# A change to a kernel

A Trainium2 kernel in raw Bass. Each change is traced through the code before it is run; then its result is given, and at the end why.

## The inputs

From the reference program:

~~~python
D_MODEL = 2048
BATCH = 1
SEQ = 512
DEPTH = 1
DEC_BATCH = 8
DEC_SEQ = 1
PAST_LEN = 2048
PAGE_SIZE = 128
HEAD_DIM = 64
D_RWKV = D_MODEL // 2
D_ATT = D_MODEL - D_RWKV
D_MIX = D_RWKV + D_ATT
N_RWKV_HEADS = D_RWKV // HEAD_DIM
N_ATT_HEADS = D_ATT // HEAD_DIM
LORA_W = 96
LORA_A = 96
SHIFT_W = 3 * D_RWKV + LORA_W + LORA_A
D_IN = SHIFT_W + D_RWKV + 4 * D_ATT
DIL_PATTERNS = ((128, 1), (512, 4), (2048, 16))
WIN_MAX = max(w for w, _ in DIL_PATTERNS)
BLK = 128
RMS_EPS = 1e-6
GN_EPS = 64e-5
L2_EPS = 1e-12
kernel_name = 'rwkv7_dilated_swa_parallel_heads_step'
_drawn_inputs = setup_inputs
def setup_inputs(seed: int = 0) -> dict:
    key = jax.random.key(seed)
    ks = jax.random.split(key, 24)
    f32 = jnp.float32
    buf = min(WIN_MAX, PAST_LEN)
    nrm = lambda k, shape, s: s * jax.random.normal(k, shape, f32)
    return {
        'x_prompt': nrm(ks[0], (BATCH, SEQ, D_MODEL), 1.0),
        'x_sample': nrm(ks[1], (DEC_BATCH, DEC_SEQ, D_MODEL), 1.0),
        'state_wkv': nrm(ks[2], (DEC_BATCH, N_RWKV_HEADS, HEAD_DIM, HEAD_DIM), 0.3),
        'state_shift': nrm(ks[3], (DEC_BATCH, SHIFT_W), 1.0),
        'cache_k_win': nrm(ks[4], (DEC_BATCH, buf, N_ATT_HEADS, HEAD_DIM), 1.0),
        'cache_v_win': nrm(ks[5], (DEC_BATCH, buf, N_ATT_HEADS, HEAD_DIM), 1.0),
        'norm_w': 1.0 + nrm(ks[6], (D_MODEL,), 0.05),
        'w_in': nrm(ks[7], (D_MODEL, D_IN), D_MODEL ** -0.5),
        'mu_shift': jax.random.uniform(ks[8], (SHIFT_W,), f32, 0.0, 1.0),
        'w0': jax.random.uniform(ks[9], (D_RWKV,), f32, -2.5, 0.5),
        'w_up': nrm(ks[10], (LORA_W, D_RWKV), 0.5 * LORA_W ** -0.5),
        'a0': nrm(ks[11], (D_RWKV,), 0.5),
        'a_up': nrm(ks[12], (LORA_A, D_RWKV), 0.5 * LORA_A ** -0.5),
        'k_k': 0.85 + nrm(ks[13], (D_RWKV,), 0.05),
        'k_a': 1.0 + nrm(ks[14], (D_RWKV,), 0.05),
        'r_k': nrm(ks[15], (N_RWKV_HEADS, HEAD_DIM), 0.1),
        'gn_w': 1.0 + nrm(ks[16], (D_RWKV,), 0.05),
        'gn_b': nrm(ks[17], (D_RWKV,), 0.05),
        'q_norm': 1.0 + nrm(ks[18], (HEAD_DIM,), 0.05),
        'k_norm': 1.0 + nrm(ks[19], (HEAD_DIM,), 0.05),
        'w_out': nrm(ks[20], (D_MIX, D_MODEL), D_MIX ** -0.5),
    }
def setup_inputs(seed=0):
    import zlib
    import numpy as np
    out = dict(_drawn_inputs(seed))
    spreads = {}
    factors = {'k_k': 3.301, 'gn_w': 2.974, 'gn_b': 3.022, 'q_norm': 8.0}
    for name, (base, spread) in spreads.items():
        noise = np.random.default_rng([zlib.crc32(name.encode()), seed]).standard_normal(out[name].shape)
        drawn = base * np.exp(spread * noise) if base else spread * noise
        out[name] = __import__('jax').numpy.asarray(drawn.astype(out[name].dtype))
    for name, factor in factors.items():
        out[name] = (out[name] * factor).astype(out[name].dtype)
    return out
~~~

## The kernel

This version passes the check below. Parts that the changes do not touch are left out, as marked.

~~~python
from contextlib import ExitStack
import numpy as np
import concourse.bass as bass
from concourse import mybir
from concourse.alu_op_type import AluOpType as ALU
ACT = mybir.ActivationFunctionType
F32 = mybir.dt.float32
F32R = mybir.dt.float32r
D = 2048
T = 512
NB = 8
TT = T + NB
HT = TT // 2
HD = 64
DR = D // 2
# ... lines 16 to 23 left out
C = 128
NC = T // C
MID = C // 2 - 1
LEVELS = 7
# ... lines 28 to 43 left out
def multiplicity(dist):
    dist = np.asarray(dist)
    ok = dist >= 0
    return ((ok & (dist <= 128)).astype(np.float32) + (ok & (dist % 4 == 0) & (dist <= 512))
            + (ok & (dist % 16 == 0) & (dist <= 2048))).astype(np.float32)
def constants():
    p = np.arange(128)[:, None]
    f = np.arange(128)[None, :]
    out = {}
    out["ident"] = (p == f)
# ... lines 54 to 63 stand in the diff
    out["place"] = p % 16 == np.arange(16)[None, :]
    out["gather"] = p // 16 == np.arange(NB)[None, :]
    ca = {k: np.ascontiguousarray(v, dtype=np.float32) for k, v in out.items()}
    slopes = 2.0 ** (-8.0 * np.arange(1, NH + 1) / NH)
    dist = (T - 128) + p - np.arange(T)[None, :]
    mult = multiplicity(dist)
# ... lines 70 to 79 left out
    at, n = {}, 0
    for k, v in table.items():
        at[k] = (n, n + v.shape[1])
        n += v.shape[1]
    return at, n
AT_A, NCA = layout(CONST_A)
AT_B, NCB = layout(CONST_B)
class Steps:
    def __init__(self, names, ahead=True):
        self.first = len(names) if ahead else 0
        self.names = names
        self.n = len(names)
        self.index = {k: j for j, k in enumerate(names)}
        assert len(self.index) == self.n
        self.turn = 0
    def at(self, i, name):
        return i * self.n + (self.first + self.index[name] + 1)
    def start(self, i):
        return i * self.n + self.first
    def one(self, name):
        assert self.names[self.turn % self.n] == name, (self.names[self.turn % self.n], name)
        self.turn += 1
        return 1
class Arena:
    def __init__(self, base, size):
        self.base, self.size, self.pos = base, size, 0
    def take(self, *shape):
        n = int(np.prod(shape))
        a = self.base[:, self.pos:self.pos + n]
        self.pos += n
        assert self.pos <= self.size, (self.pos, self.size)
        if len(shape) == 2:
            a = a.rearrange("p (a b) -> p a b", a=shape[0])
        elif len(shape) == 3:
            a = a.rearrange("p (a b c) -> p a b c", a=shape[0], b=shape[1])
        return a
# ... lines 116 to 123 stand in the diff
JS = [(h, b) for b in range(QB) for h in range(2)]
BEHIND_B = {"ssum": 6, "tokv": 2, "stok": 2, "qb": 14,
            **{f"s{b}": (4, 2, 2, 2)[b] for b in range(QB)},
# ... lines 127 to 135 left out
    out, at = {}, 0
# ... lines 137 to 140 left out
def build(nc, x_prompt, x_sample, state_wkv, state_shift, cache_k, cache_v, norm_w, w_in, mu_shift,
# ... lines 142 to 156 left out
    with ExitStack() as ctx:
# ... lines 158 to 166 left out
        CA = sb("CA", [128, NCA])
# ... lines 168 to 171 left out
        AREN = sb("AREN", [128, ARENA_N])
        ACC = [ctx.enter_context(nc.psum_tensor(f"acc{j}", [128, 2, 512], F32)) for j in range(2)]
        HB = ctx.enter_context(nc.psum_tensor("head_banks", [128, 4, 512], F32))
        ca = {k: CA[:, a:b] for k, (a, b) in AT_A.items()}
        ident, blk, blkmean = ca["ident"], ca["blk"], ca["blkmean"]
        def bc(a, n):
            return a.unsqueeze(1).to_broadcast([a.shape[0], n, a.shape[1]])
# ... lines 179 to 186 left out
        a_pe, a_act, a_dve, a_pool = sem("a_pe"), sem("a_act"), sem("a_dve"), sem("a_pool")
        b_pe, b_act, b_dve, b_pool = sem("b_pe"), sem("b_act"), sem("b_dve"), sem("b_pool")
        c_pe, c_act, c_dve, c_pool = sem("c_pe"), sem("c_act"), sem("c_dve"), sem("c_pool")
        s_passed = sem("waits_passed")
# ... lines 191 to 196 left out
        s_sst, o_sst = sem("sample_state_landed"), sem("sample_state_out")
# ... lines 198 to 222 left out
        GR = aa.take(NC, 8, C)
        NN = aa.take(2 * NC, C)
        RHS, U, S = aa.take(2, 128), aa.take(NC, 128), aa.take(NC, 128)
# ... lines 226 to 228 left out
        RV = aa.take(6, HD)
        V8, SA8, Y8 = aa.take(8), aa.take(8), aa.take(8)
        early = aa.pos
        SGW, KSQ, SSM, RN = aa.take(TT), aa.take(TT), aa.take(TT), aa.take(TT)
        LS, LC = aa.take(T), aa.take(NC, C + 1)
        E1, E2 = aa.take(NC, C + 1), aa.take(NC, C + 1)
# ... lines 235 to 243 stand in the diff
        Y, YC, YSQ = GBF[:, 0:TT], GBF[:, TT:2 * TT], GBF[:, 2 * TT:3 * TT]
        MIXO = BT
        lo = Arena(AREN, ARENA_N)
# ... lines 247 to 251 left out
        SL, SSL, QW = ba.take(2), ba.take(1), ba.take(2)
# ... lines 253 to 265 left out
        BTB = ba.take(2, T)
# ... lines 267 to 278 left out
        PE_P = Steps(["rows", "shift", *[f"x{k}" for k in range(KT)], "ltail"], ahead=False)
        ACT_P = Steps([*[f"{s}{t}" for t in (4, 0, 1, 2, 3) for s in ("sq", "ln", "rs")],
                       *[f"hi{k}" for k in range(KT)], "tanh", "ltail"], ahead=False)
        DVE_P = Steps(["zrow", "bias", "xn4", "xn0", "xn1", "xn2", "xn3", "rows", "shift",
                       *[f"lo{k}" for k in range(KT)],
# ... lines 284 to 308 stand in the diff
                        + [f"t{2 * b}", f"t{2 * b + 1}", f"o{b}"]]
        PE_B = Steps(["ssum", "tokk", "tokv", "stok", "qb", *seq, "sct", "pwt", "av", "avt"])
        ACT_B = Steps(["ln", "rn", "tokk", "tokv", "stok", "sgg", "ex0", "ex1",
                       *[x for j in range(nj) for x in [f"tp{j}"] + two_on("ex", j)], "sex", "pwc", "avc"])
        DVE_B = Steps(["kn", "qn", "sl", "gate",
# ... lines 314 to 316 left out
        POOL_B = Steps(["bt", "bts"])
# ... lines 318 to 330 left out
        def round_half(act, g, k, M=128):
# ... lines 332 to 334 left out
            act.activation(WH[:, k % 2, :, 0:M], WR[:, k % 4, :, 0:M], ACT.Copy).then_inc(s_hi, 1)
        def rest_half(pool, g, k, M=128):
# ... lines 337 to 340 left out
            pool.tensor_tensor(WL[:, k % 2, :, 0:M], WR[:, k % 4, :, 0:M],
                               WH[:, k % 2, :, 0:M].bitcast(F32), ALU.subtract).then_inc(s_lo, 1)
# ... lines 343 to 356 left out
        def evacuate(act, g, t, dst, M=128, at=None):
            act.wait_ge(s_half, g * 4 + (2 * t + 2 if at is None else at + 1))
            act.activation(dst, ACC[t % 2][0:M, :, 0:HT], ACT.Copy).then_inc(s_evac, 1)
# ... lines 360 to 364 left out
        def act_feed(act, span, g, name, dst, ahead=True):
# ... lines 366 to 374 left out
        def half_of(a, l, which):
            m = 2 ** l
# ... lines 377 to 385 stand in the diff
        block = ctx.enter_context(nc.Block())
        HBF = HB[:, :, :].rearrange("p a b -> p (a b)")
# ... lines 388 to 391 left out
        def w_half(off, i, k):
            cols = w_view[:, :, off:off + DR].rearrange("p t (i c) -> p t i c", i=PAIRS)
            return cols[:, 8 * (k % 2):8 * (k % 2) + 8, i, :]
        @block.sync
        def _(sp):
# ... lines 397 to 414 left out
            for s, n in ((o_tail, 32), (o_state, 32), (o_mix, 16), (o_sst, 16), (o_k, 16), (o_v, 16), (o_skv, 32),
                         (s_krow, 16), (s_vrow, 16), (c_dve, 2), (c_pe, 2), (o_y[0], 32), (o_y[1], 32)):
                sp.sem_inc(s, n)
# ... lines 418 to 422 left out
            def lora_up(i):
                if not isinstance(i, int) or i > 0:
                    sp.wait_ge(a_pe, PE_A.at(i - 1, "lora"))
# ... lines 426 to 434 left out
            def states_out(i):
                sp.wait_ge(a_dve, DVE_A.at(i, "ry"))
                sp.dma_start(half_t(wkv_s)[i], S1).then_inc(o_sst, 16)
# ... lines 438 to 455 left out
            def caches(i):
                if not isinstance(i, int) or i > 0:
                    sp.wait_ge(b_dve, DVE_B.at(i - 1, "pr2"))
                for n, (dst, view, s) in enumerate(((KC, kc_view, s_kc), (VC, vc_view, s_vc))):
                    if n == 1 and (not isinstance(i, int) or i > 0):
                        sp.wait_ge(b_pe, PE_B.at(i - 1, "av"))
                    cols = view.rearrange("s b (i c) -> s b i c", i=PAIRS)
                    sp.dma_start(dst[:, 0, :, :], cols[WIN - 128:WIN, :, i, :]).then_inc(s, 16)
                    sp.dma_start(dst[0:96, 1, :, :], cols[WIN - 512:WIN - 128:4, :, i, :]).then_inc(s, 16)
                    sp.dma_start(dst[0:96, 2, :, :], cols[0:WIN - 512:16, :, i, :]).then_inc(s, 16)
# ... lines 466 to 488 left out
            def x_again(m, t):
                cols = xp.rearrange("p t (m u c) -> p t m u c", u=2, c=128)
                scol = xs.rearrange("b (m u c) -> b m u c", u=2, c=128)
                sp.wait_ge(c_dve, done(0, m, 2))
                sp.dma_start(XR[:, t, :, :], cols[:, :, m, t, :]).then_inc(s_xr[t], 16)
# ... lines 494 to 496 left out
            for q, (a, b, pairs) in enumerate(((0, KT // 2, 0), (KT // 2, KT - 1, PAIRS - 1), (KT - 1, KT, PAIRS))):
                sp.wait_ge(o_mix, done(0, PAIRS + pairs, 16))
# ... lines 499 to 510 left out
        def _(pool):
            pool.sem_inc(a_pool, POOL_A.n)
            pool.sem_inc(b_pool, POOL_B.n)
# ... lines 514 to 517 left out
            def pair_a(i, g, ahead=True):
                def feed(name):
                    pool_feed(pool, span_a, g, name, ahead)
                pool.wait_ge(a_act, ACT_A.at(i, "sgg"))
# ... lines 522 to 542 stand in the diff
            pair_a(PAIRS - 1, group_b(0))
            def pair_b(i, g, ahead=True, fill=True):
                def feed(name):
                    if fill:
                        pool_feed(pool, span_b, g, name, ahead)
                feed("ssum")
                pool.wait_ge(b_dve, DVE_B.at(i, "sl"))
                pool.sem_inc(s_passed, 1)
                pool.wait_ge(s_cb, 16)
                for h in range(2):
                    bt = pool.tensor_scalar(BTB[:, h, :], cb["dist"], SL[:, h:h + 1], 1.0, ALU.mult, ALU.mult)
                bt.then_inc(b_pool, POOL_B.one("bt"))
# ... lines 555 to 562 left out
            for k in range(KT):
                pool.wait_ge(c_act, ACT_CP.at(0, f"hi{k}"))
                pool.tensor_tensor(XL[:, k, :], XL[:, k, :].bitcast(F32), XH[:, k, :].bitcast(F32),
                                   ALU.subtract).then_inc(c_pool, 1)
# ... lines 567 to 572 left out
        def _(pe):
            pe.sem_inc(a_pe, PE_A.n)
            pe.sem_inc(b_pe, PE_B.n)
            pe.wait_ge(s_const, 16)
            pe.wait_ge(s_rows, 16 * N_ROWS)
            pe.transpose(HB[:, 0, 0:ROWS], ROWT[0:ROWS, :], ident[0:ROWS, 0:ROWS]).then_inc(p_pe, PE_P.one("rows"))
# ... lines 579 to 612 left out
            def pair_a(i, g):
                def fill(name):
                    pe_fill(pe, span_a, g, name)
                def step(mm, name):
# ... lines 617 to 624 left out
                mm.then_inc(a_pe, PE_A.one("lora"))
# ... lines 626 to 629 left out
                mm.then_inc(a_pe, PE_A.one("kk"))
# ... lines 631 to 633 left out
                mm.then_inc(a_pe, PE_A.one("tail"))
                fill("tail")
                pe.wait_ge(a_dve, DVE_A.at(i, "prod"))
                pe.wait_ge(a_act, ACT_A.at(i, "tail"))
                for hf in range(2):
                    mm = pe.matmul(HB[:, 2 + hf, 0:HT], blk, T1[:, hf * HT:(hf + 1) * HT], start=True, stop=True)
                mm.then_inc(a_pe, PE_A.one("bonus"))
# ... lines 641 to 646 left out
                mm.then_inc(a_pe, PE_A.one("vec"))
# ... lines 648 to 669 left out
                pe.wait_ge(a_act, ACT_A.at(i, "vec"))
                grams(1, (0, 1))
                pe.wait_ge(a_dve, DVE_A.at(i, "g01"))
                grams(2, (2, 3))
                pe.wait_ge(a_dve, DVE_A.at(i, "g11"))
                transposed_n(0, 0, "nn01")
                pe.wait_ge(a_dve, DVE_A.at(i, "g20"))
                grams(3, (1, 2))
                pe.wait_ge(a_act, ACT_A.at(i, "nn01"))
                by_token("tokb", 0, BT)
                pe.wait_ge(a_dve, DVE_A.at(i, "g30"))
                by_token("tokk", 1, KTL)
                pe.wait_ge(a_dve, DVE_A.at(i, "g31"))
                by_token("tokv", 2, M3[:, 2])
                transposed_n(2, 3, "nn23")
                pe.wait_ge(a_act, ACT_A.at(i, "tokb"))
                for h in range(2):
                    mm = pe.matmul(HB[:, 0, 0:6 * HD], ca["spread"][0:NB, 128 * h:128 * (h + 1)],
                                   VEC[0:NB, :, HD * h:HD * (h + 1)], start=(h == 0), stop=(h == 1))
# ... lines 689 to 749 stand in the diff
                    if c:
                        pe.matmul(HB[:, 3, 0:128], AR[:, c, 0, :], S[:, c - 1, :], start=True, stop=False,
                                  skip_group_check=True)
                    for h in range(2):
                        cols = slice(HD * h, HD * (h + 1))
                        mm = pe.matmul(HB[:, 3, cols], GR[:, c, 4 * h + 2, :], TOKV[:, c, cols], start=(c == 0 and h == 0),
                                       stop=True, skip_group_check=True)
                    mm.then_inc(a_pe, PE_A.one(f"rhs{c}"))
                    fill(f"rhs{c}")
                    pe.wait_ge(a_act, ACT_A.at(i, f"rhs{c}"))
                    if c:
# ... lines 761 to 767 stand in the diff
                    pe.wait_ge(a_act, ACT_A.at(i, f"u{c}"))
                    if c:
                        pe.matmul(HB[:, 2, 0:128], ident, S[:, c - 1, :], start=True, stop=False)
# ... lines 771 to 777 left out
                    for h in range(2):
                        cols = slice(HD * h, HD * (h + 1))
# ... lines 780 to 809 left out
            def pair_b(i, g, last_one=False):
                def fill(name):
                    if not last_one:
                        pe_fill(pe, span_b, g, name)
                    elif name in BEHIND_LAST:
                        for n in BEHIND_LAST[name]:
                            mix_unit(n)
# ... lines 817 to 828 left out
                mm.then_inc(b_pe, PE_B.one("tokk"))
# ... lines 830 to 852 left out
                for b in range(QB):
# ... lines 854 to 864 left out
                    for t in range(b + 1):
                        for h in range(2):
                            cols = slice(HD * h, HD * (h + 1))
# ... lines 868 to 931 left out
        def _(act):
# ... lines 933 to 963 left out
            for k in range(1, 8):
# ... lines 965 to 969 left out
                if k == 3:
                    act.wait_ge(p_dve, DVE_P.at(0, "lmix"))
                    act.activation(TW[0:LORA, :], ML[0:LORA, 0, :], ACT.Tanh)
                    act.activation(AD[0:LORA, :], ML[0:LORA, 1, :], ACT.Copy).then_inc(p_act, ACT_P.one("tanh"))
                if k == 6:
                    act.wait_ge(p_pe, PE_P.at(0, "ltail"))
                    act.activation(LTAIL[0:NB + 1, :, :], HB[0:NB + 1, 0, 0:2 * LORA].rearrange("p (a b) -> p a b", a=2),
                                   ACT.Copy).then_inc(p_act, ACT_P.one("ltail"))
# ... lines 978 to 983 left out
            def pair_a(i, g, z_next):
                def feed(name):
                    act_feed(act, span_a, g, name, z_next)
# ... lines 987 to 989 left out
                act.wait_ge(a_pe, PE_A.at(i, "lora"))
# ... lines 991 to 1008 left out
                act.activation(DCS, SGW[:, T:TT], ACT.Exp, scale=-DEC).then_inc(a_act, ACT_A.one("dcs"))
                act.wait_ge(a_pe, PE_A.at(i, "tail"))
                act.wait_ge(o_tail, done(0, i, 32))
                act.activation(TAIL[0:NB + 1, :, :].rearrange("p a b -> p (a b)"), HB[0:NB + 1, 2, 0:384], ACT.Copy)\
                   .then_inc(a_act, ACT_A.one("tail"))
                act.wait_ge(a_act, ACT_A.at(i, "tail"))
# ... lines 1015 to 1019 left out
                act.wait_ge(a_pe, PE_A.at(i, "vec"))
                act.activation(VEC[0:NB, :, :].rearrange("p a b -> p (a b)"), HBF[0:NB, 0:768], ACT.Copy)\
                   .then_inc(a_act, ACT_A.one("vec"))
# ... lines 1023 to 1029 left out
                for name, bank, dst in (("tokb", 0, TOKB), ("tokk", 1, TOKK), ("tokv", 2, TOKV), ("nn23", 3, NN[:, 4:8, :])):
                    act.wait_ge(a_pe, PE_A.at(i, name))
                    act.activation(dst.rearrange("p a b -> p (a b)"), HB[:, bank, :], ACT.Copy)\
                       .then_inc(a_act, ACT_A.one(name))
                    feed(name)
                act.wait_ge(a_pe, PE_A.at(i, "bcast"))
# ... lines 1036 to 1053 stand in the diff
                    feed(f"rhs{c}")
                    act.wait_ge(a_pe, PE_A.at(i, f"u{c}"))
                    act.activation(U[:, c, :], HB[:, 0, 0:128], ACT.Copy, scale=-1.0).then_inc(a_act, ACT_A.one(f"u{c}"))
                    feed(f"u{c}")
                    feed(f"s{c}")
                    feed(f"y{c}")
                act.wait_ge(a_pe, PE_A.at(i, "st"))
                act.wait_ge(o_state, done(0, i, 32))
                act.activation(ST, HB[:, 3, 0:128], ACT.Copy).then_inc(a_act, ACT_A.one("st"))
                act.activation(Y[:, T:TT], HB[:, 3, 128:128 + NB], ACT.Copy)
                act.activation(Y[:, 0:T], HB[:, 1, :], ACT.Copy).then_inc(a_act, ACT_A.one("y"))
# ... lines 1065 to 1080 left out
            def next_a(i):
                def dst(s):
                    if s == 0:
                        act.wait_ge(a_pool, POOL_A.at(i, "gate"))
                        act.wait_ge(a_pe, PE_A.at(i, "tail"))
# ... lines 1086 to 1102 left out
            def mix_tile(k):
                act.wait_ge(s_mt[0 if k < KT // 2 else 1 if k < KT - 1 else 2], 16)
                act.activation(XH[:, k, :], XL[:, k, :].bitcast(F32), ACT.Copy).then_inc(c_act, ACT_CP.one(f"hi{k}"))
            def pair_b(i, g, fills=True):
                def dst(s):
                    if s == 0:
                        act.wait_ge(b_dve, DVE_B.at(i, "gate"))
                        act.wait_ge(b_pe, PE_B.at(i, "stok"))
                    return two(ZB[:, s, :])
                def feed(name):
                    if fills:
                        act_feed(act, span_b, g, name, dst, ahead=True)
# ... lines 1115 to 1239 left out
        def _(dve):
            dve.sem_inc(a_dve, DVE_A.n)
            dve.sem_inc(b_dve, DVE_B.n)
# ... lines 1243 to 1246 left out
            dve.memset(BIAS[:, 2:3], 0.5 * LNS * float(np.log(2.0))).then_inc(p_dve, DVE_P.one("bias"))
# ... lines 1248 to 1258 left out
            for k in range(KT):
                dve.wait_ge(p_act, ACT_P.at(0, f"hi{k}"))
                dve.scalar_tensor_tensor(out=XL[:, k, :], in0=HBF[:, 1024 * (k % 2):1024 * (k % 2) + TT],
                                         scalar=PT[:, ROW_NW + k:ROW_NW + k + 1], in1=XH[:, k, :].bitcast(F32),
                                         op0=ALU.mult, op1=ALU.subtract).then_inc(p_dve, DVE_P.one(f"lo{k}"))
# ... lines 1264 to 1298 left out
            def pair_a(i, next_shift=True):
                def after(name):
                    dve.wait_ge(a_dve, DVE_A.at(i, name))
                dve.wait_ge(a_dve, DVE_A.start(i))
                dve.tensor_copy(PGN, par_view[:, i, NPV - 2:NPV]).then_inc(a_dve, DVE_A.one("gnp"))
                dve.wait_ge(a_pe, PE_A.at(i, "kk"))
                dve.tensor_scalar(two(SSM), HB[:, 0:2, 0:HT], L2_EPS * L2_EPS, None, ALU.max)\
# ... lines 1306 to 1311 stand in the diff
                scan.then_inc(a_dve, DVE_A.one("scan"))
                after("scan")
                lsc = LS.rearrange("p (c t) -> p c t", c=NC)
                dve.tensor_tensor(LC[:, :, 1:C + 1], lsc, lsc[:, :, MID:MID + 1].to_broadcast([128, NC, C]), ALU.subtract)\
# ... lines 1316 to 1318 left out
                after("lc0")
                dve.tensor_copy(GL[:, NC - 1:NC], LC[:, NC - 1, C:C + 1]).then_inc(a_dve, DVE_A.one("gl0"))
# ... lines 1321 to 1327 stand in the diff
                   .then_inc(a_dve, DVE_A.one("kp"))
                after("kp")
# ... lines 1330 to 1332 left out
                dve.scalar_tensor_tensor(out=KK, in0=M3[:, 1], scalar=P_["k_k"], in1=RN, op0=ALU.mult, op1=ALU.mult)\
                   .then_inc(a_dve, DVE_A.one("kk"))
                after("kk")
                dve.wait_ge(a_act, ACT_A.at(i, "e1"))
                dve.tensor_tensor(AR[:, :, 0, :], by_chunk(KK), E1[:, :, 0:C], ALU.mult).then_inc(a_dve, DVE_A.one("at"))
# ... lines 1338 to 1341 left out
                dve.wait_ge(o_mix, done(0, i, 16))
                dve.wait_ge(a_act, ACT_A.at(i, "e2"))
                dve.tensor_tensor(by_chunk(BT), by_chunk(KKA), E2[:, :, 1:C + 1], ALU.mult).then_inc(a_dve, DVE_A.one("bt"))
                dve.tensor_tensor(by_chunk(KTL), by_chunk(KP), E2[:, :, 1:C + 1], ALU.mult).then_inc(a_dve, DVE_A.one("kt"))
                dve.wait_ge(a_pe, PE_A.at(i, "bonus"))
                dve.tensor_tensor(two(BON), HB[:, 2:4, 0:HT], two(M3[:, 2]), ALU.mult).then_inc(a_dve, DVE_A.one("bon"))
                causal = ca["causal"].rearrange("p (k t) -> p k t", k=2).unsqueeze(1).to_broadcast([128, 2, 2, C])
                def masked(c, h, bank):
                    dve.wait_ge(a_pe, PE_A.at(i, f"g{c}{h}"))
# ... lines 1351 to 1393 stand in the diff
                                             op0=ALU.mult, op1=ALU.mult)\
                       .then_inc(a_dve, DVE_A.one(f"s{c}"))
                r, w, kq, v, kk, kka = (RV[:, j, :] for j in range(6))
                row = lambda a: a.unsqueeze(1).to_broadcast([128, 8, HD])
                col = lambda a: a.unsqueeze(2).to_broadcast([128, 8, HD])
# ... lines 1399 to 1408 left out
                dve.tensor_tensor(PX, S0, row(kk), ALU.mult).then_inc(a_dve, DVE_A.one("p1"))
                after("p1")
                dve.tensor_reduce(SA8, PX, mybir.AxisListType.X, ALU.add).then_inc(a_dve, DVE_A.one("sa"))
# ... lines 1412 to 1416 left out
                dve.tensor_tensor(S1, S1, PX, ALU.subtract).then_inc(a_dve, DVE_A.one("sb"))
# ... lines 1418 to 1425 left out
                dve.tensor_reduce(Y8, PX, mybir.AxisListType.X, ALU.add).then_inc(a_dve, DVE_A.one("ry"))
                after("ry")
                dve.tensor_tensor(PXF[:, 0:128].rearrange("p (j v) -> p j v", v=8),
                                  ca["place"].unsqueeze(2).to_broadcast([128, 16, 8]),
                                  Y8.unsqueeze(1).to_broadcast([128, 16, 8]), ALU.mult).then_inc(a_dve, DVE_A.one("ye"))
                state(3)
                dve.wait_ge(a_pe, PE_A.at(i, "mean"))
                dve.tensor_tensor(two(YC), two(Y), HB[:, 0:2, 0:HT], ALU.subtract).then_inc(a_dve, DVE_A.one("yc"))
# ... lines 1434 to 1442 left out
                dve.wait_ge(a_pool, POOL_A.at(i, "gate"))
# ... lines 1444 to 1451 left out
            dve.wait_ge(o_sst, done(0, PAIRS, 16))
            dve.wait_ge(o_state, done(0, PAIRS, 32))
            dve.wait_ge(o_tail, done(0, PAIRS, 32))
# ... lines 1455 to 1457 left out
            def pair_b(i):
                def after(name):
                    dve.wait_ge(b_dve, DVE_B.at(i, name))
# ... lines 1461 to 1474 left out
                dve.tensor_tensor(GGB, GGB, ZB[:, 3, :], ALU.mult).then_inc(b_dve, DVE_B.one("gate"))
# ... lines 1476 to 1508 left out
                    dve.tensor_tensor_reduce(out=PP[:, j % 2, 0:n], in0=EE[:, j % 2, 0:n], in1=cb["mult"][:, T - n:T],
                                             scale=1.0, scalar=0.0, op0=ALU.mult, op1=ALU.add,
                                             accum_out=ZS[:, j:j + 1]).then_inc(b_dve, DVE_B.one(f"pm{j}"))
# ... lines 1512 to 1573 left out
~~~

## The check

Each version is built for the chip and then run in the instruction-level simulator with its race detector on. The run must end, and the outputs must be finite and agree with the reference within bounds. A version can fail by a data race, a semaphore race, a deadlock, NaN or inf, wrong values, a read of memory that it has not written, or a refusal by the build. The simulator fills memory that was never written with NaN and refuses most reads of bytes that still belong to an earlier tile.

## Change 1, to the kernel above

~~~diff
--- before.py
+++ after.py
@@ -54,10 +54,14 @@
     out["blk"] = (p // HD == f // HD)
     out["blkmean"] = (p // HD == f // HD) / HD
     out["causal"] = np.concatenate([p < f, p <= f], axis=1)
+    q = np.arange(64)[:, None]
+    g = np.arange(64)[None, :]
+    both = lambda a: np.concatenate([a, a], axis=0)
+    out["ident64"] = both(q == g)
     for lv in range(LEVELS - 1):
         m = 2 ** lv
-        out[f"lev{lv}"] = (p // (2 * m) == f // (2 * m)) & (p % (2 * m) >= m) & (f % (2 * m) < m)
-    out["lev0t"] = out["lev0"].T
+        out[f"lev{lv}t"] = both((q // (2 * m) == g // (2 * m)) & (q % (2 * m) < m) & (g % (2 * m) >= m))
+    out["lev0"] = both((q // 2 == g // 2) & (q % 2 > g % 2))
     out["ones"] = np.ones((128, C))
     out["spread"] = np.concatenate([(p == f // 16) & (f // 8 % 2 == h) for h in range(2)], axis=1)
     out["group"] = p % 8 == np.arange(8)[None, :]
@@ -116,8 +120,8 @@
 LV = range(1, LEVELS)
 GRAMS = ("g00", "g01", "g10", "g11", "g20", "g21", "nn01", "g30", "g31")
 UNITS = 4 * KT
-BEHIND_A = {"lora": 4, "kk": 3, "tail": 5, "bonus": 6, "vec": 1, "g21": 1, "tokb": 3, "nn23": 1, "bcast": 10,
-            **{f"qt{l}": 1 for l in LV if l < LEVELS - 1}, "qt6b": 1, "dx6b": 1,
+BEHIND_A = {"lora": 4, "kk": 3, "tail": 6, "bonus": 8, "vec": 2, "g21": 1, "tokb": 3, "nn23": 2, "bcast": 6,
+            "qt6b": 1, "dx6b": 1,
             **{f"{s}{c}": 1 for c in range(NC) for s in ("rhs", "u", "s")},
             **{f"y{c}": 1 for c in range(NC)}, "st": 2, "mean": 3}
 QB = T // 128
@@ -235,9 +239,9 @@
         KP, KK, KKA, T1 = aa.take(TT), aa.take(TT), aa.take(TT), aa.take(TT)
         late = Arena(AREN, ARENA_N)
         late.pos = early
-        NM = [late.take(8, C), late.take(8, C)]
-        X, XT, QT = late.take(8, C), late.take(8, C), late.take(8, C)
+        X, XT, QT = late.take(8, 64), late.take(8, 64), late.take(8, 64)
         PX, S1 = late.take(8, HD), late.take(8, HD)
+        XTF = late.take(8, C)
         assert late.pos <= aa.pos
         PXF = PX.rearrange("p a b -> p (a b)")
         GBF = GR.rearrange("p a b c -> p (a b c)")
@@ -284,25 +288,27 @@
                        "lz", "ldiff", "lds", "lmix"], ahead=False)
         last = LEVELS - 1
         PE_A = Steps(["lora", "kk", "tail", "bonus", "vec", *GRAMS, "tokb", "tokk", "tokv", "nn23", "bcast",
-                      *[f"{s}{l}" for l in LV if l < last for s in ("qt", "dy", "dx")],
+                      *[x for l in LV if l < last
+                        for x in (f"qt{l}a", f"qt{l}b", f"dy{l}a", f"dx{l}a", f"dy{l}b", f"dx{l}b")],
                       *[f"{s}{last}{h}" for s in ("qt", "dx") for h in "ab"],
                       *[f"{s}{c}" for c in range(NC) for s in ("rhs", "u", "s", "y")],
                       "st", "mean", "var"])
         ACT_A = Steps(["ksq", "sgw", "sga", "sgg", "ln", "rn", "e1", "e2", "g", "dcs", "tail", "vec",
                        "nn01", "tokb", "tokk", "tokv", "nn23", "rv",
-                       *[f"qt{l}" for l in LV],
+                       "fa", "q6b", "fb",
                        *[f"{s}{c}" for c in range(NC) for s in ("rhs", "u")],
                        "st", "y", "ysq", "yln", "yrs"])
         DVE_M = Steps(["par", "dsh", "dss", "mix"], ahead=False)
         DVE_A = Steps(["gnp", "ssm", "scan", "lcm", "lc0", "gl0", "gl", "t1", "kp", "prod",
                        "kk", "at", "kka", "rt", "bt", "kt", "bon",
-                       "g00", "g01", "g10", "g11", "g20", "g21", "xma", "xa", "xtma", "xta",
-                       "g30", "g31", "xmb", "xb", "xtmb", "xtb",
-                       *[f"{s}{l}" for l in LV if l < last for s in ("qt", "xt", "x")],
-                       *[f"{s}{last}" for s in ("qt", "xa", "xb")],
+                       "g00", "g01", "g10", "g11", "g20", "g21", "xtma", "xt0a", "g30", "g31", "xma", "x0a",
+                       "xtmb", "xt0b", "xmb", "x0b",
+                       *[x for l in LV if l < last
+                         for x in (f"q{l}a", f"q{l}b", f"xt{l}a", f"x{l}a", f"xt{l}b", f"x{l}b")],
+                       "q6a", "xf6a", "xf6b",
                        "s0", "vm", "v8", "p1", "sa", "sw", "s1", "p2", "sb", "p3", "s2", "sc", "p4", "ry", "ye", "s3",
                        "yc", "yn", "yb", "ym"])
-        POOL_A = Steps(["gate", *[f"nm{l}" for l in LV if l < last]])
+        POOL_A = Steps(["gate", "zf"])
         nj = len(JS)
         two_on = lambda s, j: [f"{s}{j + 2}"] if j + 2 < nj else []
         seq = ["s0"] + [x for b in range(QB) for x in ([f"s{b + 1}"] if b + 1 < QB else [])
@@ -377,9 +383,11 @@
             if len(a.shape) == 2:
                 return a.rearrange("p (n u m) -> p n u m", u=2, m=m)[:, :, which, :]
             return a.rearrange("p q (n u m) -> p q n u m", u=2, m=m)[:, :, :, which, :]
-        def blocks_at(l):
-            top, low = slice(0, 64), slice(64, 128)
-            return ((top, 3, 1), (low, 0, 2)) if l % 2 else ((top, 1, 3), (low, 2, 0))
+        BLOCKS = (slice(0, 64), slice(64, 128))
+        def four(h):
+            return slice(0, 4) if h == "a" else slice(4, 8)
+        def each(h):
+            return range(0, 4) if h == "a" else range(4, 8)
         half_t = lambda a: a.rearrange("b (i h) (c v) k -> i b (h c) v k", i=PAIRS, v=8)
         def done(count, i, n):
             return i * n + (1 + count) * n
@@ -522,21 +530,9 @@
                 pool.tensor_tensor(GG, GG, Z[:, 3, 1:TT + 1], ALU.mult).then_inc(a_pool, POOL_A.one("gate"))
                 for name in ("lora", "kk", "tail", "bonus", "vec", *GRAMS):
                     feed(name)
-                for l in range(1, last):
-                    if l == 1:
-                        pool.wait_ge(a_act, ACT_A.at(i, "nn23"))
-                        pool.wait_ge(a_dve, DVE_A.at(i, "bt"))
-                    elif l > 2:
-                        pool.wait_ge(a_pe, PE_A.at(i, f"qt{l - 2}"))
-                    pool.tensor_tensor(NM[(l - 1) % 2], NN, bc(ca[f"lev{l}"], 8), ALU.mult)\
-                        .then_inc(a_pool, POOL_A.one(f"nm{l}"))
-                    if l == 1:
-                        for name in ("tokb", "tokk", "tokv", "nn23", "bcast"):
-                            feed(name)
-                    if l > 1:
-                        for s in ("qt", "dy", "dx"):
-                            feed(f"{s}{l - 1}")
-                for name in PE_A.names[PE_A.index[f"qt{last - 1}"]:]:
+                pool.wait_ge(a_dve, DVE_A.at(i, "bt"))
+                pool.memset(XTF[:, :, 0:64], 0.0).then_inc(a_pool, POOL_A.one("zf"))
+                for name in PE_A.names[PE_A.index["tokb"]:]:
                     feed(name)
             for i in range(0, PAIRS - 1):
                 pair_a(i, group_a(i + 1))
@@ -689,61 +685,57 @@
                 mm.then_inc(a_pe, PE_A.one("bcast"))
                 fill("bcast")
                 for l in range(1, last):
-                    blocks = blocks_at(l)
-                    nm = NM[(l - 1) % 2]
-                    pe.wait_ge(a_pool, POOL_A.at(i, f"nm{l}"))
-                    if l == 1:
-                        pe.wait_ge(a_act, ACT_A.at(i, "rv"))
-                        pe.wait_ge(a_dve, DVE_A.at(i, "xtb"))
+                    for h, bank in (("a", 0), ("b", 2)):
+                        if l == 1:
+                            pe.wait_ge(a_act, ACT_A.at(i, "rv"))
+                            pe.wait_ge(a_dve, DVE_A.at(i, f"xt0{h}"))
+                        else:
+                            pe.wait_ge(a_dve, DVE_A.at(i, f"x{l - 1}{h}"))
+                        pe.sem_inc(s_passed, 1)
+                        for q in each(h):
+                            for k in BLOCKS:
+                                mm = pe.matmul(HB[k, bank, (q % 4) * 64:(q % 4 + 1) * 64], NN[k, q, k], XT[k, q, :],
+                                               start=True, stop=True)
+                        mm.then_inc(a_pe, PE_A.one(f"qt{l}{h}"))
+                    for h, bank_y, bank_x in (("a", 1, 0), ("b", 3, 2)):
+                        pe.wait_ge(a_dve, DVE_A.at(i, f"q{l}{h}"))
+                        if l == 1:
+                            pe.wait_ge(a_dve, DVE_A.at(i, f"x0{h}"))
+                        pe.sem_inc(s_passed, 1)
+                        for q in each(h):
+                            for k in BLOCKS:
+                                mm = pe.matmul(HB[k, bank_y, (q % 4) * 32:(q % 4 + 1) * 32], X[k, q, :],
+                                               half_of(QT[k, q, :], l, 1), start=True, stop=True)
+                        mm.then_inc(a_pe, PE_A.one(f"dy{l}{h}"))
+                        for q in each(h):
+                            for k in BLOCKS:
+                                mm = pe.matmul(HB[k, bank_x, (q % 4) * 32:(q % 4 + 1) * 32], QT[k, q, :],
+                                               half_of(X[k, q, :], l, 0), start=True, stop=True)
+                        mm.then_inc(a_pe, PE_A.one(f"dx{l}{h}"))
+                top, low = BLOCKS
+                for h, bank in (("a", 0), ("b", 1)):
+                    pe.wait_ge(a_dve, DVE_A.at(i, f"x{last - 1}{h}"))
+                    pe.sem_inc(s_passed, 1)
+                    for q in each(h):
+                        mm = pe.matmul(HB[top, bank, (q % 4) * 64:(q % 4 + 1) * 64], NN[low, q, top], XT[low, q, :],
+                                       start=True, stop=True)
+                    mm.then_inc(a_pe, PE_A.one(f"qt{last}{h}"))
+                    fill(f"qt{last}{h}")
+                for h, bank in (("a", 2), ("b", 3)):
+                    if h == "a":
+                        pe.wait_ge(a_dve, DVE_A.at(i, "q6a"))
                     else:
-                        pe.wait_ge(a_dve, DVE_A.at(i, f"xt{l - 1}"))
+                        pe.wait_ge(a_act, ACT_A.at(i, "q6b"))
                     pe.sem_inc(s_passed, 1)
-                    for q in range(8):
-                        for k, bank, _ in blocks:
-                            mm = pe.matmul(HB[k, bank, q * 64:(q + 1) * 64], nm[k, q, k], XT[k, q, k],
-                                           start=True, stop=True)
-                    mm.then_inc(a_pe, PE_A.one(f"qt{l}"))
-                    fill(f"qt{l}")
-                    pe.wait_ge(a_act, ACT_A.at(i, f"qt{l}"))
-                    pe.wait_ge(a_dve, DVE_A.at(i, f"qt{l}"))
-                    pe.sem_inc(s_passed, 1)
-                    for q in range(8):
-                        for k, _, bank in blocks:
-                            mm = pe.matmul(HB[k, bank, q * 32:(q + 1) * 32], X[k, q, k],
-                                           half_of(QT[k, q, k], l, 1), start=True, stop=True)
-                    mm.then_inc(a_pe, PE_A.one(f"dy{l}"))
-                    fill(f"dy{l}")
-                    for q in range(8):
-                        for k, bank, _ in blocks:
-                            mm = pe.matmul(HB[k, bank, q * 32:(q + 1) * 32], QT[k, q, k],
-                                           half_of(X[k, q, k], l, 0), start=True, stop=True)
-                    mm.then_inc(a_pe, PE_A.one(f"dx{l}"))
-                    fill(f"dx{l}")
-                for h in range(2):
-                    if h == 0:
-                        pe.wait_ge(a_dve, DVE_A.at(i, f"xt{last - 1}"))
-                        pe.sem_inc(s_passed, 1)
-                    for q in range(4):
-                        mm = pe.matmul(HB[0:64, 1 + h, q * 64:(q + 1) * 64], NN[64:128, 4 * h + q, 0:64],
-                                       XT[64:128, 4 * h + q, 64:128], start=True, stop=True)
-                    mm.then_inc(a_pe, PE_A.one(f"qt{last}{'ab'[h]}"))
-                    fill(f"qt{last}{'ab'[h]}")
-                for h in range(2):
-                    if h == 0:
-                        pe.wait_ge(a_dve, DVE_A.at(i, f"x{last - 1}"))
-                        pe.wait_ge(a_act, ACT_A.at(i, f"qt{last}"))
-                    else:
-                        pe.wait_ge(a_dve, DVE_A.at(i, f"qt{last}"))
-                    pe.sem_inc(s_passed, 1)
-                    for q in range(4):
-                        mm = pe.matmul(HB[0:64, (3, 0)[h], q * 64:(q + 1) * 64], X[0:64, 4 * h + q, 0:64],
-                                       QT[0:64, 4 * h + q, 64:128], start=True, stop=True)
-                    mm.then_inc(a_pe, PE_A.one(f"dx{last}{'ab'[h]}"))
-                    fill(f"dx{last}{'ab'[h]}")
+                    for q in each(h):
+                        mm = pe.matmul(HB[top, bank, (q % 4) * 64:(q % 4 + 1) * 64], X[top, q, :], QT[top, q, :],
+                                       start=True, stop=True)
+                    mm.then_inc(a_pe, PE_A.one(f"dx{last}{h}"))
+                    fill(f"dx{last}{h}")
                 for c in range(NC):
                     if c == 0:
-                        pe.wait_ge(a_dve, DVE_A.at(i, f"xb{last}"))
-                        pe.wait_ge(a_act, ACT_A.at(i, f"qt{last}"))
+                        pe.wait_ge(a_dve, DVE_A.at(i, "xf6b"))
+                        pe.wait_ge(a_pool, POOL_A.at(i, "zf"))
                     else:
                         pe.wait_ge(a_dve, DVE_A.at(i, f"s{c - 1}"))
                         pe.wait_ge(a_act, ACT_A.at(i, f"rhs{c - 1}"))
@@ -761,7 +753,7 @@
                         pe.wait_ge(a_act, ACT_A.at(i, f"u{c - 1}"))
                     for h in range(2):
                         cols = slice(HD * h, HD * (h + 1))
-                        mm = pe.matmul(HB[:, 0, cols], XT[:, 2 * c + h, :], RHS[:, c % 2, cols],
+                        mm = pe.matmul(HB[:, 0, cols], XTF[:, 2 * c + h, :], RHS[:, c % 2, cols],
                                        start=(h == 0), stop=True, skip_group_check=True)
                     mm.then_inc(a_pe, PE_A.one(f"u{c}"))
                     fill(f"u{c}")
@@ -1036,18 +1028,19 @@
                 act.activation(RV.rearrange("p a b -> p (a b)"), HB[:, 0, 0:6 * HD], ACT.Copy)\
                    .then_inc(a_act, ACT_A.one("rv"))
                 feed("bcast")
-                for l in range(1, last):
-                    act.wait_ge(a_pe, PE_A.at(i, f"qt{l}"))
-                    act.activation(QT[0:64, :, 0:64], HB[0:64, blocks_at(l)[0][1], :].rearrange("p (q t) -> p q t", q=8), ACT.Copy)\
-                       .then_inc(a_act, ACT_A.one(f"qt{l}"))
-                    for s in ("qt", "dy", "dx"):
-                        feed(f"{s}{l}")
-                act.wait_ge(a_pe, PE_A.at(i, f"qt{last}a"))
-                act.activation(QT[0:64, 0:4, 64:128], HB[0:64, 1, 0:256].rearrange("p (q t) -> p q t", q=4),
-                               ACT.Copy).then_inc(a_act, ACT_A.one(f"qt{last}"))
-                for s in ("qt", "dx"):
-                    for h in "ab":
-                        feed(f"{s}{last}{h}")
+                def whole(h):
+                    act.wait_ge(a_pool, POOL_A.at(i, "zf"))
+                    act.wait_ge(a_dve, DVE_A.at(i, f"xt{last - 1}{h}"))
+                    for k in BLOCKS:
+                        full = act.activation(XTF[k, four(h), k], XT[k, four(h), :], ACT.Copy)
+                    full.then_inc(a_act, ACT_A.one(f"f{h}"))
+                whole("a")
+                act.wait_ge(a_pe, PE_A.at(i, "qt6b"))
+                act.activation(QT[0:64, 4:8, :].rearrange("p a b -> p (a b)"), HB[0:64, 1, 0:256], ACT.Copy)\
+                   .then_inc(a_act, ACT_A.one("q6b"))
+                whole("b")
+                for s in ("qt6b", "dx6b"):
+                    feed(s)
                 for c in range(NC):
                     act.wait_ge(a_pe, PE_A.at(i, f"rhs{c}"))
                     act.activation(RHS[:, c % 2, :], HB[:, 3, 0:128], ACT.Copy).then_inc(a_act, ACT_A.one(f"rhs{c}"))
@@ -1306,6 +1299,7 @@
                    .then_inc(a_dve, DVE_A.one("ssm"))
                 by_chunk = lambda a: a[:, 0:T].rearrange("p (c t) -> p c t", c=NC)
                 dve.wait_ge(a_act, ACT_A.at(i, "sgw"))
+                dve.wait_ge(o_sst, done(0, i, 16))
                 for c in range(NC):
                     scan = dve.tensor_tensor_scan(LS[:, c * C:(c + 1) * C], ca["ones"], SGW[:, c * C:(c + 1) * C], 0.0,
                                                   ALU.mult, ALU.add)
@@ -1321,7 +1315,6 @@
                 dve.tensor_tensor(GL[:, 0:NC - 1], LC[:, 0:NC - 1, C], LC[:, 1:NC, 0], ALU.subtract)\
                    .then_inc(a_dve, DVE_A.one("gl"))
                 dve.wait_ge(a_act, ACT_A.at(i, "sga"))
-                dve.wait_ge(o_sst, done(0, i, 16))
                 dve.tensor_scalar(T1, A_, 1.0, P_["k_a"], ALU.subtract, ALU.mult).then_inc(a_dve, DVE_A.one("t1"))
                 after("t1")
                 dve.scalar_tensor_tensor(out=KP, in0=T1, scalar=1.0, in1=M3[:, 1], op0=ALU.add, op1=ALU.mult)\
@@ -1351,43 +1344,50 @@
                     dve.tensor_tensor(GR[:, c, 4 * h:4 * h + 4, :].rearrange("p (s k) t -> p s k t", s=2),
                                       HB[:, bank, :].rearrange("p (s k t) -> p s k t", s=2, k=2), causal, ALU.mult)\
                        .then_inc(a_dve, DVE_A.one(f"g{c}{h}"))
-                def blocks_of_two(hn, c):
-                    xh, xth = X[:, 2 * c:2 * c + 4, :], XT[:, 2 * c:2 * c + 4, :]
-                    dve.wait_ge(a_act, ACT_A.at(i, "nn01" if hn == "a" else "nn23"))
-                    dve.tensor_tensor(xh, NN[:, 2 * c:2 * c + 4, :], bc(ca["lev0"], 4), ALU.mult)\
-                       .then_inc(a_dve, DVE_A.one(f"xm{hn}"))
-                    after(f"xm{hn}")
-                    dve.tensor_tensor(xh, bc(ident, 4), xh, ALU.subtract).then_inc(a_dve, DVE_A.one(f"x{hn}"))
-                    dve.tensor_tensor(xth.rearrange("p (c h) t -> p c h t", h=2),
-                                      GR.rearrange("p c (h x) t -> p c h x t", h=2)[:, c:c + 2, :, 0, :],
-                                      ca["lev0t"].unsqueeze(1).unsqueeze(1).to_broadcast([128, 2, 2, C]), ALU.mult)\
-                       .then_inc(a_dve, DVE_A.one(f"xtm{hn}"))
-                    after(f"xtm{hn}")
-                    dve.tensor_tensor(xth, bc(ident, 4), xth, ALU.subtract).then_inc(a_dve, DVE_A.one(f"xt{hn}"))
+                def first_xt(h, c):
+                    xth = XT[:, four(h), :]
+                    after(f"g{c + 1}1")
+                    for k in BLOCKS:
+                        xm = dve.tensor_tensor(xth[k].rearrange("p (c h) t -> p c h t", h=2),
+                                               GR.rearrange("p c (h x) t -> p c h x t", h=2)[k, c:c + 2, :, 0, k],
+                                               ca["lev0t"][k].unsqueeze(1).unsqueeze(1).to_broadcast([64, 2, 2, 64]), ALU.mult)
+                    xm.then_inc(a_dve, DVE_A.one(f"xtm{h}"))
+                    after(f"xtm{h}")
+                    dve.tensor_tensor(xth, bc(ca["ident64"], 4), xth, ALU.subtract).then_inc(a_dve, DVE_A.one(f"xt0{h}"))
+                def first_x(h):
+                    xh = X[:, four(h), :]
+                    dve.wait_ge(a_act, ACT_A.at(i, "nn01" if h == "a" else "nn23"))
+                    for k in BLOCKS:
+                        xm = dve.tensor_tensor(xh[k], NN[k, four(h), k], bc(ca["lev0"][k], 4), ALU.mult)
+                    xm.then_inc(a_dve, DVE_A.one(f"xm{h}"))
+                    after(f"xm{h}")
+                    dve.tensor_tensor(xh, bc(ca["ident64"], 4), xh, ALU.subtract).then_inc(a_dve, DVE_A.one(f"x0{h}"))
                 for c, banks in enumerate(((2, 3), (0, 1), (2, 3), (1, 2))):
                     if c == 3:
-                        blocks_of_two("a", 0)
+                        first_xt("a", 0)
                     for h in range(2):
                         masked(c, h, banks[h])
-                blocks_of_two("b", 2)
+                first_x("a")
+                first_xt("b", 2)
+                first_x("b")
+                for l in range(1, last):
+                    for h, bank in (("a", 0), ("b", 2)):
+                        dve.wait_ge(a_pe, PE_A.at(i, f"qt{l}{h}"))
+                        dve.tensor_tensor(QT[:, four(h), :], HB[:, bank, 0:256].rearrange("p (q t) -> p q t", q=4),
+                                          bc(ca[f"lev{l}t"], 4), ALU.mult).then_inc(a_dve, DVE_A.one(f"q{l}{h}"))
+                    for h, bank_y, bank_x in (("a", 1, 0), ("b", 3, 2)):
+                        for name, to, dst, bank, which in (("dy", "xt", XT, bank_y, 1), ("dx", "x", X, bank_x, 0)):
+                            dve.wait_ge(a_pe, PE_A.at(i, f"{name}{l}{h}"))
+                            part = half_of(dst[:, four(h), :], l, which)
+                            dve.tensor_tensor(part, part, HB[:, bank, 0:128].rearrange("p (q n m) -> p q n m", q=4, m=2 ** l),
+                                              ALU.subtract).then_inc(a_dve, DVE_A.one(f"{to}{l}{h}"))
                 quarter = lambda a: a.rearrange("p (q t) -> p q t", q=4)
-                for l in range(1, last):
-                    dve.wait_ge(a_pe, PE_A.at(i, f"qt{l}"))
-                    dve.tensor_copy(QT[64:128, :, 64:128], HB[64:128, blocks_at(l)[1][1], :].rearrange("p (q t) -> p q t", q=8))\
-                       .then_inc(a_dve, DVE_A.one(f"qt{l}"))
-                    for name, step, dst, which in (("dy", "xt", XT, 1), ("dx", "x", X, 0)):
-                        dve.wait_ge(a_pe, PE_A.at(i, f"{name}{l}"))
-                        for k, bank_x, bank_t in blocks_at(l):
-                            part = half_of(dst[k, :, k], l, which)
-                            sub = dve.tensor_tensor(part, part, HB[k, bank_t if which else bank_x, 0:256]
-                                                    .rearrange("p (q n m) -> p q n m", q=8, m=2 ** l), ALU.subtract)
-                        sub.then_inc(a_dve, DVE_A.one(f"{step}{l}"))
-                dve.wait_ge(a_pe, PE_A.at(i, f"qt{last}b"))
-                dve.tensor_copy(QT[0:64, 4:8, 64:128], quarter(HB[0:64, 2, 0:256])).then_inc(a_dve, DVE_A.one(f"qt{last}"))
-                for h in range(2):
-                    dve.wait_ge(a_pe, PE_A.at(i, f"dx{last}{'ab'[h]}"))
-                    dve.tensor_scalar(XT[0:64, 4 * h:4 * h + 4, 64:128], quarter(HB[0:64, (3, 0)[h], 0:256]), -1.0, None,
-                                      ALU.mult).then_inc(a_dve, DVE_A.one(f"x{'ab'[h]}{last}"))
+                dve.wait_ge(a_pe, PE_A.at(i, "qt6a"))
+                dve.tensor_copy(QT[0:64, 0:4, :], quarter(HB[0:64, 0, 0:256])).then_inc(a_dve, DVE_A.one("q6a"))
+                for h, bank in (("a", 2), ("b", 3)):
+                    dve.wait_ge(a_pe, PE_A.at(i, f"dx6{h}"))
+                    dve.tensor_scalar(XTF[0:64, four(h), 64:128], quarter(HB[0:64, bank, 0:256]), -1.0, None,
+                                      ALU.mult).then_inc(a_dve, DVE_A.one(f"xf6{h}"))
                 def state(c):
                     dve.wait_ge(a_pe, PE_A.at(i, f"s{c}"))
                     dve.scalar_tensor_tensor(out=S[:, c, :], in0=HB[:, 2, 0:128], scalar=G[:, c:c + 1], in1=blk,
~~~

### Trace

1. Hunks in order.
 - Constants: `ident64`, `lev{lv}t` for 0..5 and `lev0` become 64 wide and stacked twice. `lev1`..`lev5` in full width go.
 - `BEHIND_A`: new fill counts.
 - Arena: `NM` goes. `X`, `XT`, `QT` shrink to (8, 64), `PX` and `S1` move, `XTF` (8, 128) is new.
 - `Steps`: new names on PE, ACT, DVE and Pool.
 - `BLOCKS`, `four`, `each` replace `blocks_at`.
 - Pool: mask products replaced by a memset of `XTF`, step `zf`.
 - PE: levels in halves a and b over banks 0 to 3. `u{c}` reads `XTF`.
 - ACT: `whole`, `q6b`.
 - DVE: the `o_sst` wait moves from before `t1` to before `scan`. New `first_xt`, `first_x`, level loop and `xf6`.

2. Do the step names match the issue order?
 - PE issues qt1a, qt1b, dy1a, dx1a, dy1b, dx1b per level, then qt6a, qt6b, dx6a, dx6b. The list has that order.
 - DVE: `first_xt("a")` runs at c == 3, after g21, then g30, g31, xma, x0a, xtmb, xt0b, xmb, x0b, then q1a, q1b, xt1a, x1a, xt1b, x1b, up to q6a, xf6a, xf6b. This agrees.
 - ACT issues fa, q6b, fb; Pool issues gate, zf. `one` raises no assertion here.

3. Fill counts. The old `BEHIND_A` sums to 62 and the new one to 58, with `UNITS` 64 for 16 k-tiles. The passing code was already not equal to 64, so an equality with `UNITS` is not what the span code requires. How leftovers are placed is in left-out lines, so nothing is concluded from 58.

4. Constants. At level 0, `lev0t` is q%2 < 1 and g%2 >= 1 in one pair, the strict upper element. `lev0` is its transpose. `ca["lev0"][k]` has 64 partitions, and `bc` takes `a.shape[0]`, so the shapes match `NN[k, four(h), k]`, 64 x 4 x 64. The selection of `CONST_A` is partly left out.

5. Level arithmetic. Old code masked NN before the product; new code masks the result with `lev{l}t`. NN times a block-diagonal XT, then the cross-block mask, selects the same cross blocks: each element of the masked result depends on NN entries in that same cross block. Level 6 uses `NN[low, q, top]` and `XT[low]`, giving the top-right block after X times Q with sign -1. The values are right.

6. Handshakes for l = 1, 3, 5.
 - `qt1a` writes bank 0 after `rv` and `xt0a`; `rv` freed bank 0. `qt1b` writes bank 2 after `xt0b`, and tokv was evacuated before `rv`.
 - `dy1a` waits for `q1a` and `x0a`, and `dx1a` overwrites bank 0 only after `q1a` read it.
 - `qt3a` waits for `x2a`, which follows `xt2a` on DVE and has read bank 0.
 - `qt6a` waits for `x5a`, `qt6b` for `x5b`; banks 0 and 1 are then free. `dx6a` takes bank 2 after `x5b` by PE order.
 Semaphore reuse and RAW on X, XT and QT are closed by these waits.

7. Row tiles. `for k in BLOCKS:` now writes `HB[k, bank, ...]` from row tile 0 and row tile 64 in turn, both into the same bank. The removed `blocks_at` kept the two in different banks. The Trainium skill's PSUM page quotes the vendor: different row tiles cannot access the same PSUM bank at the same time, and software must keep them apart. Its own measured error concerns one bank and one quadrant, while here partitions 0-63 and 64-127 differ in quadrant. So this is a possible bank conflict, not settled by the page.

8. Arena map, offsets from `early` in fp32 columns.
 - Early side: SGW 0-520, KSQ 520-1040, SSM 1040-1560, RN 1560-2080, LS 2080-2592, LC 2592-3108, E1 3108-3624, E2 3624-4140, KP 4140-4660, KK to 5180, KKA to 5700, T1 5700-6220.
 - Old late side: S1 5632-6144, over KKA and T1. That explains the old `o_sst` wait directly before `t1`.
 - New late side: X 0-512, XT 512-1024, QT 1024-1536, PX 1536-2048, S1 2048-2560, XTF 2560-3584. The assert holds.

9. Is `XTF` free at the memset? It covers the end of LS, LC and part of E1. Pool waits for DVE `bt`, which follows `at`, `rt` (E1 readers) and the `e2` wait (ACT's LC reader). That closes. ACT `dcs` reads SGW 512-520, under XT: `first_xt` follows g21, whose PE product follows the ACT `vec` wait, later than `dcs`. That closes too.

10. Is every byte of `XTF` written before `u0`? Memset gives columns 0:64 on all partitions; `whole` gives top 0:64 and low 64:128 after `zf`; `xf6` gives top 64:128. PE waits for `xf6b`, `zf` and then ACT `rhs0`, which is after `fb`. Closed.

11. Who touches new S1 (2048-2560) in the next pair? `states_out` issues `sp.dma_start(half_t(wkv_s)[i], S1).then_inc(o_sst, 16)` after `ry`. That DMA reads until `o_sst` is raised. DVE now waits `done(0, i, 16)` before the scan writes LS 2080-2592, so LS is covered. But RN ends at 2080, and S1 begins at 2048: 32 columns, RN columns 488-519, are shared.

12. Follow RN. DVE reads `in1=RN` over all 520 columns for KK, so all of RN is written each pair, and the ACT step is `rn`, in the order ksq, sgw, sga, sgg, ln, rn, e1. Its input comes from DVE `ssm`. On DVE, `ssm` is issued and incremented before `dve.wait_ge(o_sst, ...)`. For i = 1, `o_sst` must reach 32 for the DMA of pair 0 to be done; nothing in the printed lines keeps ACT from seeing `ssm` and writing RN while it is still at 16. The lines around ACT `ln` and `rn` are left out but unchanged, and in the old layout RN did not meet S1 (1560-2080 against 5632-6144), so no `o_sst` wait was needed there. PE `kk` precedes `ssm` and shows no such wait either. The write of RN and the DMA read of S1 are unordered in the printed lines.

13. Other early writers on the same queue pair: `ksq` and `sgw` overwrite X, XT and a little of QT, whose last PE readers precede `st`, which ACT awaited. SSM overlaps PX 1536-1560, written by `ye` on DVE; its PE read precedes the next `kk`, awaited before `ssm`. Both are ordered.

14. Weighing. Build assertions, values and the level handshakes hold as far as printed. The firmest fault is ACT's RN write of pair 1 against the state DMA reading S1 of pair 0, with the moved wait one stage too late; the shared-bank row tiles point to the same class. The forecast is that the race detector reports a data race. What could overturn it is an ordering wait in the left-out ACT or SP lines.

Verdict before the run: it fails with a data race (chance of passing: 22 in 100).

### Result

The version passed the check. It also gave the right result on a Trainium2 chip.

## Why change 1 passed

A near version failed with a data race:

~~~text
RaceCondition: Single-core race (core 0)
READ(AREN) without proper synchronization with prior op WRITE(AREN) which is DVE instruction #65, but this READ is only synchronized with DVE instructions through #64.
Prior Instruction I-16877 : DVE TensorTensor wait:S[a_pe]>=80 out=[dt.float32@AREN_set+11678:[[26000, 128], [1, 512]]] in=[dt.float32@head_banks_set:[[2048, 128], [1, 512]], dt.float32@CA_set+384:[[1568, 128], [0, 2], [1, 256]]] op=AluOpType.mult  update:S[a_dve]++1
[cut]
~~~

From that version to this one:

~~~diff
--- before.py
+++ after.py
@@ -1347,4 +1347,5 @@
                 def first_xt(h, c):
                     xth = XT[:, four(h), :]
+                    after(f"g{c + 1}1")
                     for k in BLOCKS:
                         xm = dve.tensor_tensor(xth[k].rearrange("p (c h) t -> p c h t", h=2),
~~~

The easiest break is `first_xt`. It reads `GR`, which `masked` wrote on the same DVE queue. The old `blocks_of_two` first waited on ACT's `nn01`, and PE issues that product only after `g11`, so the `GR` read was ordered. `first_xt` no longer reads `NN` and loses that wait. `after(f"g{c + 1}1")` replaces it: `g11` for half a, `g31` for half b.

The near version lacks exactly this line. The message's write has the shape of `masked` and waits for `S[a_pe]>=80`. `PE_A` has 72 steps, so in pair 0 this is `g10`, instruction #65. The reader is likely `first_xt("a", 0)`, which the message does not name. By then DVE has waited for PE's `g21`, issued after PE waited for `g01`; this explains order only through #64.

The rule comes from the message, and the Trainium skill's VectorE page agrees that the drain does not make a same-engine read-after-write safe. The `S1` overlap with `LS` is held by `dve.wait_ge(o_sst, done(0, i, 16))` before `scan`.

The trace in hindsight. Step 12 says: "The write of RN and the DMA read of S1 are unordered in the printed lines." That is true as worded, and the 32-column overlap is counted correctly, but ACT's `ln` and `rn` lines are not printed. The question was open, and step 14 went wrong by treating it as the firmest fault, with the moved wait "one stage too late". The passing run reports no such race; which line orders it cannot be read here.

Step 7 left a row-tile conflict open, and step 14 counted it toward a failure. The printed slices keep the two tiles in different quadrants, while the error in the Trainium skill's PSUM page was measured within one quadrant. The version passed, also on the chip.

No step visited the read of `GR` in `first_xt`. Step 6 closed the read-after-write of X, XT and QT without it. Comparing `blocks_of_two`, which waited for `nn01`, with `first_xt` would have shown the lost ordering and the `after` line that restores it.

To carry over. When a change splits or reorders a DVE helper, list for each read the wait that ordered it before, including one reached indirectly through PE and ACT, and find its replacement. A suspected race whose writer's waits are unprinted stays open and should not carry the forecast.
